# A change to a kernel

A Trainium2 kernel in raw Bass. Each change is traced through the code before it is run; then its result is given, and at the end why.

## The inputs

From the reference program:

~~~python
D_MODEL = 1024
BATCH = 1
SEQ = 1024
DEPTH = 1
DEC_BATCH = 8
DEC_SEQ = 4
PAST_LEN = 1024
PAGE_SIZE = 128
N_META = 16
CONV_WIDTH = 512
CONV_K = 3
N_HEADS = 8
QK_NOPE = 64
QK_ROPE = 32
QK_HEAD = QK_NOPE + QK_ROPE
V_HEAD = 64
Q_LORA = 384
KV_LORA = 256
ROPE_THETA = 10000.0
ATTN_SCALE = QK_HEAD ** -0.5
NEG_INF = -1e30
Q_BLOCK = 128
PEER_HEADS = 8
PEER_NKEYS = 128
PEER_EXPERTS = PEER_NKEYS * PEER_NKEYS
PEER_QDIM = 256
PEER_HALF = PEER_QDIM // 2
PEER_TOPK = 16
PEER_BLOCK = 256
EPS = 1e-6
IN_WIDTHS = (CONV_WIDTH, CONV_WIDTH, CONV_WIDTH, Q_LORA, KV_LORA, QK_ROPE, D_MODEL, D_MODEL)
IN_TOTAL = sum(IN_WIDTHS)
IN_OFFSETS = np.cumsum(IN_WIDTHS)[:-1].tolist()
kernel_name = 'mla_shortconv_peer_hybrid'
~~~

The reference program's inputs, by name, type and shape:

~~~text
x_prompt: float32 [1, 1024, 1024]
x_sample: float32 [8, 4, 1024]
cache_ckv: float32 [1, 80, 128, 256]
cache_krope: float32 [1, 80, 128, 32]
state_conv: float32 [1, 8, 2, 512]
page_table: int32 [8, 8]
meta_tokens: float32 [16, 1024]
norm_mix: float32 [1, 1024]
w_in: float32 [1, 1024, 4256]
conv_w: float32 [1, 3, 512]
w_conv_out: float32 [1, 512, 1024]
g_q_lat: float32 [1, 384]
w_uq: float32 [1, 384, 8, 96]
g_q_nope: float32 [1, 64]
g_q_rope: float32 [1, 32]
g_kv_lat: float32 [1, 256]
g_k_rope: float32 [1, 32]
w_uk: float32 [1, 256, 8, 64]
w_uv: float32 [1, 256, 8, 64]
g_k_nope: float32 [1, 64]
w_attn_out: float32 [1, 512, 1024]
w_mix_out: float32 [1, 1024, 1024]
norm_ffn: float32 [1, 1024]
w_peer_q: float32 [1, 1024, 2048]
peer_sub_keys: float32 [1, 2, 8, 128, 128]
peer_u: float32 [1, 16384, 1024]
peer_v: float32 [1, 16384, 1024]
~~~

## The kernel

This version passes the check below. Parts that the changes do not touch are left out, as marked.

~~~python
from contextlib import ExitStack
import numpy as np
import concourse.bass as bass
from concourse import mybir
F32 = mybir.dt.float32
F32R = mybir.dt.float32r
BF16 = mybir.dt.bfloat16
U32 = mybir.dt.uint32
I32 = mybir.dt.int32
ALU = mybir.AluOpType
ACT = mybir.ActivationFunctionType
AX = mybir.AxisListType
P = 128
D = 1024
KD = D // P
META, SEQ = 16, 1024
NSEQ, DSEQ = 8, 4
NS = NSEQ * DSEQ
T = META + SEQ + NS
KEYS = META + SEQ
TQ = SEQ + NS
CW = 512
CT = CW // P
QL, KVL, ROPE, NOPE, VH, NH = 384, 256, 32, 64, 64, 8
QT, KT = QL // P, KVL // P
HD = NOPE + ROPE
SCALE = float(HD) ** -0.5
PAST, PAGE = 1024, 128
NPG = PAST // PAGE
SK = PAST + DSEQ
# ... lines 31 to 47 stand in the diff
C_R32 = C_KV + P
C_ID = C_R32 + P
C_SEL = C_ID + P
C_MASK = C_SEL + 4 * NS
C_SMASK = C_MASK + P + META
C_IOTA = C_SMASK + DSEQ
# ... lines 54 to 60 stand in the diff
        self.arrived = [ctx.enter_context(nc.semaphore(f"{name}_in{s}")) for s in range(2)]
        self.sources = sources
# ... lines 63 to 69 stand in the diff
        G = sb("gain", [P, KD])
        SQ = sb("sq", [P, 2, T])
        RT = sb("root", [P, T])
        SS = ctx.enter_context(nc.psum_tensor(tag + "ss", [P, 3, 512], F32))
        gain_in, sq_ready, sq_used, root_ready, inv_ready, h_ready = (
            sem(n) for n in ("gain_in", "sq_ready", "sq_used", "root_ready", "inv_ready", "h_ready"))
        x_in = [sem(f"x_in{k}") for k in range(KD // 2)] if x_dram is not None else None
        block = ctx.enter_context(nc.Block())
        @block.sync
        def _(sp):
            if x_dram is not None:
                for k in range(KD):
# ... lines 82 to 91 stand in the diff
                if x_dram is not None:
                    act.wait_ge(x_in[k // 2], 32)
                if k >= 2:
                    act.wait_ge(sq_used, k - 1)
                act.activation(SQ[:, k % 2, :], X[:, k, :], ACT.Square).then_inc(sq_ready, 1)
            act.wait_ge(sq_used, KD)
            for c, (a, n) in enumerate(CHUNKS):
                act.activation(RT[:, a:a + n], SS[:, c, 0:n], ACT.Sqrt,
                               bias=K[:, C_EPS:C_EPS + 1]).then_inc(root_ready, 1)
        @block.tensor
        def _(pe):
            for k in range(KD):
                pe.wait_ge(sq_ready, k + 1)
                for c, (a, n) in enumerate(CHUNKS):
                    mm = pe.matmul(SS[:, c, 0:n], K[:, C_MEAN:C_MEAN + P], SQ[:, k % 2, a:a + n],
                                   start=(k == 0), stop=(k == KD - 1))
                mm.then_inc(sq_used, 1)
        @block.vector
        def _(dve):
            for c, (a, n) in enumerate(CHUNKS):
                dve.wait_ge(root_ready, c + 1)
                dve.reciprocal(RT[:, a:a + n], RT[:, a:a + n]).then_inc(inv_ready, 1)
            dve.wait_ge(inv_ready, 3)
            dve.wait_ge(gain_in, 16)
            for k in range(KD):
                dve.scalar_tensor_tensor(H[:, k, :], X[:, k, :], G[:, k:k + 1], RT[:],
                                         ALU.mult, ALU.mult).then_inc(h_ready, 1)
            dve.wait_ge(h_ready, KD)
def conv_stage(nc, H, YC, weights, ahead, d):
    with ExitStack() as ctx:
        sb = lambda n, s, dt=F32: ctx.enter_context(nc.sbuf_tensor("cv_" + n, s, dt))
        sem = lambda n: ctx.enter_context(nc.semaphore("cv_" + n))
        W, w_in = weights.tile, weights.arrived
# ... lines 125 to 128 left out
        Y = sb("y", [P, TQ])
# ... lines 130 to 133 left out
        PS = ctx.enter_context(nc.psum_tensor("cv_ps", [P, 2, 3, 512], F32))
        small_in, proj, copied, u_part, chan_done, step, stored = (
            sem(n) for n in ("small_in", "proj", "copied", "u_part", "chan_done", "step", "stored"))
        block = ctx.enter_context(nc.Block())
# ... lines 138 to 178 left out
        def _(dve):
# ... lines 180 to 182 left out
            with dve.Fori(0, CT // 2) as o:
                for s in range(2):
# ... lines 185 to 205 left out
                    ys = Y[:, SEQ:TQ].rearrange("p (s q) -> p s q", q=DSEQ)
# ... lines 207 to 218 left out
def rope(dve, out, x, swapped, CS, a, n, step, at, rows=slice(0, P)):
# ... lines 220 to 226 left out
def latent_stage(nc, H, K, CQ, CKV, KR, CS, weights, ahead, out_kept, d):
    with ExitStack() as ctx:
        sb = lambda n, s, dt=F32: ctx.enter_context(nc.sbuf_tensor("lt_" + n, s, dt))
        sem = lambda n: ctx.enter_context(nc.semaphore("lt_" + n))
        NB = QT + KT + 1
        W, w_in = weights.tile, weights.arrived
        SQ = sb("sq", [P, 2, T])
        RT = sb("root", [P, 3, T])
        G = sb("gains", [P, NB])
        SW = sb("swap", [P, T])
        PS = ctx.enter_context(nc.psum_tensor("lt_ps", [P, 3, 512], F32))
# ... lines 238 to 240 left out
        block = ctx.enter_context(nc.Block())
        dst = [CQ[:, i, :] for i in range(QT)] + [CKV[:, i, :] for i in range(KT)] + [KR[:, :]]
        first = {0: 0, 1: 0, 2: 0, 3: 1, 4: 1, 5: 2}
        last = {2: 0, 4: 1, 5: 2}
        mean = [C_ONES, C_KV, C_R32]
        @block.sync
        def _(sp):
            sp.dma_start(G[:], d["g_lat"]).then_inc(small_in, 16)
            sp.dma_start(CS[:], d["cossin"]).then_inc(small_in, 16)
            ahead.load(sp)
            for b in range(2, NB):
                sp.wait_ge(proj, b - 1)
                sp.dma_start(W[:, b % 2], d["w_lat"][b]).then_inc(w_in[b % 2], 16)
            sp.wait_ge(step, 13)
            sp.dma_start(d["o_ckv"], CKV[:]).then_inc(out_kept, 16)
            sp.dma_start(d["o_kr"], KR[0:ROPE, :]).then_inc(out_kept, 16)
# ... lines 257 to 317 left out
def known(x):
    return isinstance(x, int)
def query_stage(nc, K, CQ, CKV, KR, CS, QABS, QRS, weights, out_kept, d):
    with ExitStack() as ctx:
        sb = lambda n, s, dt=F32: ctx.enter_context(nc.sbuf_tensor("qr_" + n, s, dt))
        sem = lambda n: ctx.enter_context(nc.semaphore("qr_" + n))
        WQ, WK = 0, QT * HD
        W, w_in = weights.tile, weights.arrived
        WUT = sb("wukT", [NOPE, NH, KVL])
        G = sb("gains", [P, 2])
        S = sb("spread", [ROWS, NJ * HD])
# ... lines 329 to 336 left out
        PS = ctx.enter_context(nc.psum_tensor("qr_ps", [P, 8, 512], F32))
        SUMS, SPREAD, ABS = 3, 5, 7
        stored = [sem(f"stored{s}") for s in range(2)]
        small_in, spread_in, raw, sq, ss, root, inv, spread, normed, step, ready, qabs = (
            sem(n) for n in ("small_in", "spread_in", "raw", "sq", "ss", "root", "inv", "spread", "normed", "step", "ready", "qabs"))
        block = ctx.enter_context(nc.Block())
# ... lines 343 to 479 left out
        sb = lambda n, s, dt=F32: ctx.enter_context(nc.sbuf_tensor("pr_" + n, s, dt))
        sem = lambda n: ctx.enter_context(nc.semaphore("pr_" + n))
# ... lines 482 to 492 left out
        AT = sb("at", [P, NH // 2, P])
        PS = ctx.enter_context(nc.psum_tensor("pr_ps", [P, 8, 512], F32))
        BASE, SIDE, TURN, OUT = (0, 2), 4, 5, 7
        qk_in = [sem(f"qk_in{s}") for s in range(2)]
        (w_in, rope_in, side, side_set, step, score, negmax, probs, inv, turned, pt_act, pt_dve, pv, oset, stored) = (
            sem(n) for n in ("w_in", "rope_in", "side", "side_set", "step", "score", "negmax", "probs", "inv",
                             "turned", "pt_act", "pt_dve", "pv", "oset", "stored"))
        block = ctx.enter_context(nc.Block())
# ... lines 501 to 504 left out
        before = lambda i: sum(groups(j) for j in range(i))
# ... lines 506 to 530 left out
            def load(h, s):
                if not known(h) or h >= 2:
                    sp.wait_ge(score, (h - 1) * NQ)
                hd = bass.ds(h, 1)
                sp.dma_start(Q[:, s, :], d["s_q"][hd].rearrange("o p n -> (o p) n")).then_inc(qk_in[s], 16)
                sp.dma_start(KH[0:NOPE, s, :], d["s_k"][hd].rearrange("o p n -> (o p) n")).then_inc(qk_in[s], 16)
# ... lines 537 to 703 left out
    def __init__(self, nc, ctx, d):
        sb = lambda n, s, dt=F32: ctx.enter_context(nc.sbuf_tensor("ch_" + n, s, dt))
        sem = lambda n: ctx.enter_context(nc.semaphore("ch_" + n))
        self.d = d
        self.PTB = sb("pages", [1, NSEQ * NPG], I32)
        self.C = sb("c", [P, 2, NPG, KVL])
        self.R = sb("r", [P, 2, NPG, ROPE])
        self.WK = sb("wuk", [P, KT, NH * NOPE])
        self.tbl_in, self.w_in = sem("tbl_in"), sem("w_in")
        self.page_in = [sem(f"page_in{s}") for s in range(2)]
# ... lines 714 to 721 left out
    def load(self, sp):
        sp.dma_start(self.PTB[:], self.d["pages"]).then_inc(self.tbl_in, 16)
        sp.wait_ge(self.tbl_in, 16)
        self.load_sequence(sp, 0, 0)
        sp.dma_start(self.WK[:], self.d["w_uk"]).then_inc(self.w_in, 16)
        self.load_sequence(sp, 1, 1)
def decode_stage(nc, K, CKV, KR, QABS, QRS, cached, ahead, d):
    with ExitStack() as ctx:
        sb = lambda n, s, dt=F32: ctx.enter_context(nc.sbuf_tensor("dc_" + n, s, dt))
        sem = lambda n: ctx.enter_context(nc.semaphore("dc_" + n))
        C, R, WK, page_in, w_in = cached.C, cached.R, cached.WK, cached.page_in, cached.w_in
# ... lines 733 to 746 left out
        PS = ctx.enter_context(nc.psum_tensor("dc_ps", [P, 8, 512], F32))
# ... lines 748 to 751 left out
        block = ctx.enter_context(nc.Block())
        CK = [(0, 344), (344, 344), (688, SK - 688)]
        NC = len(CK)
        TB = 6
# ... lines 756 to 770 left out
        def _(sp):
            sp.dma_start(WV[:], d["w_uv"]).then_inc(wv_in, 16)
            ahead.load(sp)
            with sp.Fori(1, NSEQ // 2) as o:
                for s in range(2):
                    sp.wait_ge(ol, o * 2 + s - 1)
                    cached.load_sequence(sp, o * 2 + s, s)
            sp.wait_ge(av, 2)
            sp.dma_start(d["s_attn"][:, :, SEQ:TQ].rearrange("h p n -> p h n"), AS[:]).then_inc(stored, 16)
            sp.wait_ge(stored, 16)
# ... lines 781 to 965 left out
def merge_stage(nc, H, YC, M, weights, ahead, d):
    with ExitStack() as ctx:
        sb = lambda n, s, dt=F32: ctx.enter_context(nc.sbuf_tensor("mg_" + n, s, dt))
        sem = lambda n: ctx.enter_context(nc.semaphore("mg_" + n))
        W, w_in = weights.tile, weights.arrived
        A = sb("a", [P, CT, TQ])
        S = sb("s", [P, 2, 2, 352])
        PS = ctx.enter_context(nc.psum_tensor("mg_ps", [P, 2, 4, 512], F32))
        a_in, proj, gates, step, done = (sem(n) for n in ("a_in", "proj", "gates", "step", "done"))
        block = ctx.enter_context(nc.Block())
        @block.sync
        def _(sp):
            for k in range(CT):
                sp.dma_start(A[:, k, :], d["s_attn"][2 * k:2 * k + 2].rearrange("a p n -> (a p) n")
                             ).then_inc(a_in, 16)
            ahead.load(sp)
            with sp.Fori(0, KD // 2 - 1) as o:
                for s in range(2):
                    sp.wait_ge(proj, o * 6 + 3 * (s + 1))
                    sp.dma_start(W[:, s], d["w_merge"][bass.ds(o * 2 + s + 2, 1)].rearrange("o p b n -> (o p) b n")
                                 ).then_inc(w_in[s], 16)
# ... lines 987 to 1004 left out
        def _(act):
            with act.Fori(0, KD // 2) as o:
                for g in range(6):
                    act.wait_ge(proj, o * 6 + g + 1)
                    act.wait_ge(done, o * 6 + max(g, 1))
                    n = 352
                    act.activation(S[:, g % 2, :, :], PS[:, g % 2, 0:2, 0:n], ACT.Sigmoid).then_inc(gates, 1)
        @block.vector
        def _(dve):
            dve.sem_inc(done, 1)
            with dve.Fori(0, KD // 2) as o:
                for g in range(6):
# ... lines 1017 to 1022 left out
                    dve.tensor_tensor(out, S[:, g % 2, 0, :], S[:, g % 2, 1, :], ALU.add).then_inc(done, 1)
def mix_stage(nc, X, M, weights, d):
    with ExitStack() as ctx:
        sem = lambda n: ctx.enter_context(nc.semaphore("mx_" + n))
        W, w_in = weights.tile, weights.arrived
        PS = ctx.enter_context(nc.psum_tensor("mx_ps", [P, 6, 512], F32))
        proj, done = sem("proj"), sem("done")
        block = ctx.enter_context(nc.Block())
        @block.sync
        def _(sp):
            with sp.Fori(0, KD // 2 - 1) as o:
                for s in range(2):
                    sp.wait_ge(proj, o * 6 + 3 * (s + 1))
                    sp.dma_start(W[:, s], d["w_mix"][bass.ds(o * 2 + s + 2, 1)].rearrange("o p b n -> (o p) b n")
                                 ).then_inc(w_in[s], 16)
        @block.tensor
        def _(pe):
            with pe.Fori(0, KD // 2) as o:
                for s in range(2):
                    pe.wait_ge(w_in[s], (o + 1) * 16)
                    if s == 0:
                        pe.wait_ge(done, o * 6 + 1)
                    for c, (a, n) in enumerate(QCH):
                        for k in range(KD):
                            mm = pe.matmul(PS[:, 3 * s + c, 0:n], W[:, s, k, :], M[:, k, a:a + n],
                                           start=(k == 0), stop=(k == KD - 1))
                        mm.then_inc(proj, 1)
        @block.vector
        def _(dve):
            dve.sem_inc(done, 1)
            with dve.Fori(0, KD // 2) as o:
                for g in range(6):
                    a, n = QCH[g % 3]
# ... lines 1056 to 1062 stand in the diff
        W, w_in = weights.tile, weights.arrived
        QS = sb("q", [P, TQ])
        S = sb("s", [P, 2, NP, NK])
        S2 = sb("s2", [P, NP, NK])
        TV = sb("tv", [P, 2, 2, NP, TOPK])
        TI = sb("ti", [P, 2, 2, NP, TOPK], U32)
# ... lines 1069 to 1075 left out
        PI = sb("ranks", [P, 2, NP, TOPK], U32)
        PF = sb("ranksf", [P, 2, NP, TOPK], BF16)
        IO = sb("iota", [P, TOPK, TOPK], BF16)
# ... lines 1079 to 1081 left out
        PS = ctx.enter_context(nc.psum_tensor("tk_ps", [P, 3, 512], F32))
        (proj, qset, score, sset, cleared, half, cand, ifset, pair, eq, picked, expo, done) = (
            sem(n) for n in ("proj", "qset", "score", "sset", "cleared", "half", "cand", "ifset", "pair", "eq",
                             "picked", "expo", "done"))
        block = ctx.enter_context(nc.Block())
        known = lambda x: isinstance(x, int)
        HALF, PAIR = 5, 8
        @block.sync
        def _(sp):
            with sp.Fori(0, PH - 1) as h:
                for s in range(2):
# ... lines 1093 to 1099 stand in the diff
            with pe.Fori(0, PH) as h:
                for s in range(2):
                    q = h * 2 + s
                    pe.wait_ge(w_in[s], h * 16 + 16)
# ... lines 1104 to 1117 left out
        def _(act):
            def copies(q, s):
# ... lines 1120 to 1125 left out
                act.wait_ge(half, q * HALF + 3)
# ... lines 1127 to 1131 left out
            def indices(h, slot):
                act.wait_ge(half, (h * 2 + 4) * HALF)
                if not known(h) or h:
                    act.wait_ge(picked, h * 2)
                act.activation(IF[:].rearrange("p c t k -> p (c t k)"),
                               TI[:, slot].rearrange("p c t k -> p (c t k)"), ACT.Copy).then_inc(ifset, 1)
# ... lines 1138 to 1185 left out
        def _(dve):
# ... lines 1187 to 1212 left out
            def pairs(h):
# ... lines 1214 to 1242 left out
                dve.tensor_copy(PF[:], PI[:]).then_inc(pair, 1)
                dve.wait_ge(pair, at + 8)
# ... lines 1245 to 1247 left out
                for c in range(2):
                    dve.tensor_tensor(EQ[:, c], PF[:, c].unsqueeze(2).to_broadcast(full),
                                      IO[:].unsqueeze(1).to_broadcast(full), ALU.is_equal).then_inc(eq, 1)
            def finish(h):
                out = lambda i: SEL[:, :, i, bass.ds(h, 1), :].rearrange("p t a k -> p t (a k)")
                dve.wait_ge(expo, h + 1)
                dve.tensor_reduce(SM[:], BW[:], AX.X, ALU.add).then_inc(done, 1)
# ... lines 1255 to 1268 left out
            dve.memset(S[:, :, NP - 1, :], 0.0).then_inc(cleared, 1)
# ... lines 1270 to 1272 left out
            dve.sem_inc(half, 2 * HALF)
# ... lines 1274 to 1277 left out
                head(o * 2, 0)
                head(o * 2 + 1, 1)
            pairs(PH - 2)
            search(PH * 2 - 1, 1, 1)
# ... lines 1282 to 1619 stand in the diff
        with ExitStack() as trunk:
            K = trunk.enter_context(nc.sbuf_tensor("K", [P, C_ALL], F32))
            SEL = trunk.enter_context(nc.sbuf_tensor("SEL", [P, NP, 3, PH, TOPK], F32))
            const_in = trunk.enter_context(nc.semaphore("const_in"))
            with nc.Block() as block:
                @block.sync
                def _(sp):
                    sp.dma_start(K[:], d["const"]).then_inc(const_in, 16)
                    sp.wait_ge(const_in, 16)
            with ExitStack() as normed:
                H = normed.enter_context(nc.sbuf_tensor("H", [P, KD, T], F32))
                with ExitStack() as mid:
# ... lines 1632 to 1634 left out
                    CKV = mid.enter_context(nc.sbuf_tensor("CKV", [P, KT, T], F32))
                    KR = mid.enter_context(nc.sbuf_tensor("KR", [P, T], F32))
                    with ExitStack() as heads:
                        CQ = heads.enter_context(nc.sbuf_tensor("CQ", [P, QT, T], F32))
                        CS = heads.enter_context(nc.sbuf_tensor("CS", [P, 2, T], F32))
                        out_kept = heads.enter_context(nc.semaphore("out_kept"))
# ... lines 1641 to 1652 left out
                        cached = Cached(nc, pages, d)
                        prompt_stage(nc, K, CKV, KR, cached, d)
                        decode_stage(nc, K, CKV, KR, QABS, QRS, cached, w_merge, d)
                    w_mix = Ahead(nc, mid, "w_mix", [P, 2, KD, P], d["w_mix"])
# ... lines 1657 to 1672 stand in the diff
    K[:, C_ONES:C_ONES + P] = 1
    K[:, C_MEAN:C_MEAN + P] = 1 / D
    K[:, C_KV:C_KV + P] = 1 / KVL
    K[:, C_R32:C_R32 + P] = (r[:, None] // ROPE == r[None] // ROPE) / ROPE
    spread = np.zeros((ROWS, NJ * HD), np.float32)
# ... lines 1678 to 1681 left out
    K[:, C_ID:C_ID + P] = np.eye(P)
    for f in range(4):
        K[:, C_SEL + f * NS:C_SEL + (f + 1) * NS] = ((2 * f + r[:, None] // NOPE) == np.arange(NS)[None] // DSEQ) / NOPE
    K[:, C_MASK:C_MASK + P + META] = np.where(np.arange(P + META)[None] <= r[:, None] + META, 0, NEG)
# ... lines 1686 to 1691 stand in the diff
    c, s = np.cos(ang).astype(np.float32), np.sin(ang).astype(np.float32)
    cs = np.stack([np.tile(np.concatenate([c, c]), (4, 1)), np.tile(np.concatenate([-s, s]), (4, 1))], 1)
    return K, np.ascontiguousarray(cs), spread
def kernel(**inputs):
# ... lines 1696 to 1698 left out
    K, cs, spread = constants()
    tiles = lambda w: w.reshape(-1, P, w.shape[1]).transpose(1, 0, 2)
# ... lines 1701 to 1709 left out
    uq, uk, uv = a["w_uq"][0], a["w_uk"][0], a["w_uv"][0]
    per_head = lambda w: w.reshape(-1, P, NH, w.shape[-1]).transpose(2, 1, 0, 3).reshape(NH, P, -1)
    feeds = {
# ... lines 1713 to 1721 left out
        "w_lat": np.concatenate([blocks(wQ), blocks(wKV), blocks(np.tile(wKR, (1, 4)))]),
        "g_lat": np.concatenate([cols(a["g_q_lat"][0]), cols(a["g_kv_lat"][0]),
                                 np.tile(a["g_k_rope"][0], 4)[:, None]], 1),
# ... lines 1725 to 1730 left out
        "cache": a["cache_ckv"][0],
        "krope": a["cache_krope"][0],
        "w_merge": np.concatenate([blocks(wGC), blocks(wGA), blocks(a["w_conv_out"][0]),
                                   blocks(a["w_attn_out"][0])], 2),
# ... lines 1735 to 1742 stand in the diff
    for name, x in feeds.items():
# ... lines 1744 to 1750 stand in the diff
    s_attn = nc.dram_tensor("s_attn", (NH, VH, TQ), F32)
# ... lines 1752 to 1764 stand in the diff
        y[:SEQ].reshape(1, SEQ, D), y[SEQ:].reshape(NSEQ, DSEQ, D),
        ckv[:KEYS].reshape(1, 1, KEYS, KVL), kr[:KEYS].reshape(1, 1, KEYS, ROPE),
        r["o_convp"].transpose(2, 1, 0).reshape(1, 1, 2, CW),
        ckv[KEYS:].reshape(1, NSEQ, DSEQ, KVL), kr[KEYS:].reshape(1, NSEQ, DSEQ, ROPE),
        r["o_convs"].transpose(2, 3, 1, 0).reshape(1, NSEQ, 2, CW),
    )
~~~

## The check

Each version is built for the chip and then run in the instruction-level simulator with its race detector on. The run must end, and the outputs must be finite and agree with the reference within bounds. A version can fail by a data race, a semaphore race, a deadlock, NaN or inf, wrong values, a read of memory that it has not written, or a refusal by the build. The simulator fills memory that was never written with NaN and refuses most reads of bytes that still belong to an earlier tile. The race detector takes semaphore waits and drains, with what follows from them, as order. Queue order serves between TensorE's matmuls and transposes, except in the row-tile case below; on another engine it does not order a compute instruction's write after an earlier compute instruction's read, whatever the distance. It also counts as data races, when nothing orders them, two engines on one PSUM bank and 32-partition quadrant, reads included; two matmuls from different row tiles of one tiling mode into one bank and quadrant; and two Pool instructions in which different Q7 cores both read or both write the same 16 partitions, the cores being counted from each operand's start partition. A wait on an engine's compute instruction covers its earlier compute instructions. Most reads of SBUF or PSUM bytes last written under another tensor's name are refused, padding included.

## Change 1, to the kernel above

~~~diff
--- before.py
+++ after.py
@@ -31,17 +31,13 @@
 NEG = -1e30
 PH, NK, TOPK = 8, 128, 16
 HC = PH * 2
-TT = 96
-NT = TQ // TT
 PICK = PH * TOPK
 EPS = 1e-6
 CHUNKS = [(0, 360), (360, 360), (720, 352)]
 QCH = [(0, 352), (352, 352), (704, 352)]
-GRP = 2
 NP = -(-TQ // P)
 LAST = TQ - (NP - 1) * P
 BANKS = [(0, 4), (4, 4), (8, NP - 8)]
-TILES = [(0, 4), (4, 4), (8, NT - 8)]
 C_ONES = 0
 C_MEAN = C_ONES + P
 C_KV = C_MEAN + P
@@ -54,7 +50,8 @@
 C_EPS = C_IOTA + P
 NJ, ROWS = 6, 9
 C_SUM = C_EPS + 1
-C_ALL = C_SUM + NJ * ROWS
+C_ID4 = C_SUM + NJ * ROWS
+C_ALL = C_ID4 + NS
 class Ahead:
     def __init__(self, nc, ctx, name, shape, sources):
         self.tile = ctx.enter_context(nc.sbuf_tensor(name, shape, F32))
@@ -63,7 +60,7 @@
     def load(self, sp):
         for s in range(2):
             sp.dma_start(self.tile[:, s], self.sources[s]).then_inc(self.arrived[s], 16)
-def norm_stage(nc, tag, X, H, K, g_dram, ahead, x_dram=None, h_dram=None, h_kept=None):
+def norm_stage(nc, tag, X, H, K, g_dram, ahead, x_dram=None):
     with ExitStack() as ctx:
         sb = lambda n, s, d=F32: ctx.enter_context(nc.sbuf_tensor(tag + n, s, d))
         sem = lambda n: ctx.enter_context(nc.semaphore(tag + n))
@@ -82,10 +79,6 @@
                     sp.dma_start(X[:, k, :], x_dram[:, k, :]).then_inc(x_in[k // 2], 16)
             sp.dma_start(G[:], g_dram).then_inc(gain_in, 16)
             ahead.load(sp)
-            if h_dram is not None:
-                for k in range(KD):
-                    sp.wait_ge(h_ready, k + 1)
-                    sp.dma_start(h_dram[:, k, :], H[:, k, META:T]).then_inc(h_kept, 16)
         @block.scalar
         def _(act):
             for k in range(KD):
@@ -1056,7 +1049,7 @@
                     x = X[:, bass.ds(o * 2 + g // 3, 1), META + a:META + a + n].rearrange("p a n -> p (a n)")
                     dve.wait_ge(proj, o * 6 + g + 1)
                     dve.tensor_tensor(x, PS[:, g, 0:n], x, ALU.add).then_inc(done, 1)
-def topk_stage(nc, K, H, SEL, weights, h_kept, d):
+def topk_stage(nc, K, H, SEL, weights, d):
     with ExitStack() as ctx:
         sb = lambda n, s, dt=F32: ctx.enter_context(nc.sbuf_tensor("tk_" + n, s, dt))
         sem = lambda n: ctx.enter_context(nc.semaphore("tk_" + n))
@@ -1093,7 +1086,6 @@
                     sp.wait_ge(score, h * 2 + s + 2)
                     sp.dma_start(W[:, s], d["w_peer"][bass.ds(h * 2 + s + 2, 1)].rearrange("o p b n -> (o p) b n")
                                  ).then_inc(w_in[s], 16)
-            sp.wait_ge(h_kept, 16 * KD)
         @block.tensor
         def _(pe):
             pe.sem_inc(score, 1)
@@ -1282,338 +1274,155 @@
             finish(PH - 2)
             pairs(PH - 1)
             finish(PH - 1)
-def route_stage(nc, K, SEL, d):
+RING, PAIRED, DIAGS = 12, 2, 4
+def gather_stage(nc, K, X, H, SEL, d):
     with ExitStack() as ctx:
-        sb = lambda n, s, dt=F32: ctx.enter_context(nc.sbuf_tensor("rt_" + n, s, dt))
-        sem = lambda n: ctx.enter_context(nc.semaphore("rt_" + n))
-        TR = sb("tr", [P, TQ])
-        TI = sb("ti", [P, 2, TQ], BF16)
-        TB = 8
-        TP = 5
-        NBT = TT // TB
-        SL = 3
-        IO = sb("iota", [P, NK, TB], BF16)
-        M1 = sb("mark1", [P, SL, NK, TB], BF16)
-        M2 = sb("mark2", [P, SL, NK, TB], BF16)
-        O1 = sb("one1", [P, SL, TB, NK])
-        OG = sb("one2g", [P, SL, TB, NK])
-        STG = sb("stage", [P, 2, NK, TT])
-        PS = ctx.enter_context(nc.psum_tensor("rt_ps", [P, 2 * SL, 512], F32))
-        stored = [sem(f"stored{s}") for s in range(2)]
-        turned, tr, ranks, mark1, mark2, one1, one2, one2v, gm, gset = (
-            sem(n) for n in ("turned", "tr", "ranks", "mark1", "mark2", "one1", "one2", "one2v", "gm", "gset"))
+        sb = lambda n, s, dt=F32: ctx.enter_context(nc.sbuf_tensor("ga_" + n, s, dt))
+        sem = lambda n: ctx.enter_context(nc.semaphore("ga_" + n))
+        UV = sb("uv", [P, RING, 2 * D])
+        IDX = sb("idx", [P, NP, PICK], U32)
+        G8 = sb("g8", [P, PICK // 4])
+        I8 = sb("idx8", [P, PICK // 4], U32)
+        A = sb("a", [P, 2, PICK])
+        GE = sb("ge", [P, 2, PICK])
+        W = sb("w", [P, 2, PICK])
+        DG = sb("diag", [P, DIAGS, P])
+        H4 = sb("h4", [P, KD, P])
+        YS = sb("ys", [P, 2, D])
+        HP = ctx.enter_context(nc.psum_tensor("ga_h", [P, 2, D], F32))
+        Y = ctx.enter_context(nc.psum_tensor("ga_y", [P, 2, D], F32))
+        landed = [sem(f"landed{r}") for r in range(RING)]
+        stored = [sem(f"stored{r}") for r in range(2)]
+        ranked, spread, fourfold, turned, dot, gelu, weighed, diag, used, copied = (
+            sem(n) for n in ("ranked", "spread", "fourfold", "turned", "dot", "gelu", "weighed", "diag", "used", "copied"))
         block = ctx.enter_context(nc.Block())
-        def tiles(eng, tile):
-            with eng.Fori(0, NT // 2) as o:
-                tile(o * 2, 0, o)
-                tile(o * 2 + 1, 1, o)
-            for t in range(NT // 2 * 2, NT):
-                tile(t, t % 2, t // 2)
+        picks = lambda t: PICK if t < NP - 1 else PICK // 4
+        tokens = lambda t: P if t < NP - 1 else LAST
+        unit = lambda t, c: t * PICK + c
+        UNITS = unit(NP - 1, picks(NP - 1))
+        pairs = lambda t: picks(t) // PAIRED
+        pair = lambda t, b: t * (PICK // PAIRED) + b
         @block.sync
         def _(sp):
-            for s in range(2):
-                sp.sem_inc(stored[s], 16)
-            def tile(t, s, o):
-                sp.wait_ge(gset, t * NBT + NBT + SL)
-                dst = d["s_route"][t] if isinstance(t, int) else \
-                    d["s_route"][bass.ds(t, 1)].rearrange("o p n -> (o p) n")
-                sp.dma_start(dst, STG[:, s].rearrange("p a b -> p (a b)")).then_inc(stored[s], 16)
-            tiles(sp, tile)
-            sp.wait_ge(stored[0], 16 * (NT - NT // 2 + 1))
-            sp.wait_ge(stored[1], 16 * (NT // 2 + 1))
+            for t in range(NP):
+                sp.wait_ge(copied, t + 1)
+                m = tokens(t)
+                sp.dma_start(d["o_y"][t * P:t * P + m, :], YS[0:m, t % 2, :]).then_inc(stored[t % 2], 16)
+            sp.wait_ge(stored[0], 16 * ((NP + 1) // 2))
+            sp.wait_ge(stored[1], 16 * (NP // 2))
+        @block.gpsimd
+        def _(pool):
+            for t in range(NP):
+                if t == 0:
+                    pool.wait_ge(ranked, 1)
+                if t == NP - 1:
+                    pool.wait_ge(spread, 8)
+                for c in range(picks(t)):
+                    u = unit(t, c)
+                    if u >= RING:
+                        pool.wait_ge(used, u - RING + 1)
+                    which = IDX[:, t, c:c + 1] if t < NP - 1 else I8[:, c:c + 1]
+                    pool.indirect_dma_start(
+                        UV[:, u % RING, :], None, d["uv"], bass.IndirectOffsetOnAxis(ap=which, axis=0)
+                    ).then_inc(landed[u % RING], 16)
         @block.tensor
         def _(pe):
-            pe.sem_inc(gm, SL)
-            for i in range(3):
-                for c, (t0, n) in enumerate(BANKS):
-                    if 3 * i + c >= 3:
-                        pe.wait_ge(tr, 3 * i + c - 2)
-                    for t in range(t0, t0 + n):
-                        m = P if t < NP - 1 else LAST
-                        mm = pe.transpose(PS[:, c, (t - t0) * P:(t - t0) * P + m],
-                                          SEL[0:m, t, i].rearrange("p h k -> p (h k)"), K[0:m, C_ID:C_ID + m])
-                    mm.then_inc(turned, 1)
-            def tile(t, slot, o):
-                with pe.Fori(0, NBT // SL) as b:
-                    for i in range(SL):
-                        n, s = t * NBT + b * SL + i, i
-                        pe.wait_ge(one1, n + 1 + SL)
-                        pe.wait_ge(one2, n + 1 + SL)
-                        pe.wait_ge(one2v, n + 1)
-                        pe.wait_ge(gset, n + 1)
-                        for j in range(TB):
-                            mm = pe.matmul(PS[:, 2 * s + j // 4, (j % 4) * NK:(j % 4 + 1) * NK], O1[:, s, j, :],
-                                           OG[:, s, j, :], start=True, stop=True, skip_group_check=True)
-                        mm.then_inc(gm, 1)
-            tiles(pe, tile)
+            def turn(t):
+                if t >= 2:
+                    pe.wait_ge(dot, unit(t - 1, 0))
+                    pe.wait_ge(copied, t - 1)
+                if t == NP - 1:
+                    pe.wait_ge(fourfold, KD)
+                at = META + t * P
+                for k in range(KD):
+                    h = H[:, k, at:at + P] if t < NP - 1 else H4[:, k, :]
+                    mm = pe.transpose(HP[:, t % 2, k * P:(k + 1) * P], h, K[:, C_ID:C_ID + P])
+                mm.then_inc(turned, 1)
+                m = tokens(t)
+                for k in range(KD):
+                    pe.matmul(Y[0:m, t % 2, k * P:(k + 1) * P], X[:, k, at:at + m], K[:, C_ID:C_ID + P],
+                              start=(k % 4 == 0), stop=False, skip_group_check=True)
+            turn(0)
+            for t in range(NP):
+                m = tokens(t)
+                for c in range(picks(t)):
+                    u = unit(t, c)
+                    if c == 16 and t + 1 < NP:
+                        turn(t + 1)
+                    pe.wait_ge(diag, u + 1)
+                    for half in range(2):
+                        mm = pe.matmul(Y[0:m, t % 2, half * 512:(half + 1) * 512], DG[:, u % DIAGS, 0:m],
+                                       UV[:, u % RING, D + half * 512:D + (half + 1) * 512],
+                                       start=False, stop=(c == picks(t) - 1), skip_group_check=True)
+                    mm.then_inc(used, 1)
         @block.scalar
         def _(act):
-            act.sem_inc(gset, SL)
-            act.sem_inc(one1, SL)
-            for i in range(3):
-                for c, (t0, n) in enumerate(BANKS):
-                    act.wait_ge(turned, 3 * i + c + 1)
-                    m = min(n * P, TQ - t0 * P)
-                    out = TI[:, i] if i < 2 else TR[:]
-                    act.activation(out[:, t0 * P:t0 * P + m], PS[:, c, 0:m], ACT.Copy).then_inc(tr, 1)
-            def widen(n, s):
-                act.wait_ge(mark1, n + 1)
-                act.wait_ge(gm, n + 1)
-                act.activation(O1[:, s], M1[:, s].rearrange("p i t -> p t i"), ACT.Copy).then_inc(one1, 1)
-            def keep(slot, n, b, i):
-                act.wait_ge(gm, n + 1 + SL)
-                s = 2 * i
-                act.activation(STG[:, slot, :, bass.ds((b * SL + i) * TB, TB)].rearrange("p i t -> p t i"),
-                               PS[:, s:s + 2, :].rearrange("p c (t i) -> p (c t) i", i=NK), ACT.Copy
-                               ).then_inc(gset, 1)
-            def tile(t, slot, o):
-                act.wait_ge(stored[slot], o * 16 + 16)
-                whole = NBT // SL - (known(t) and t == NT - 1)
-                with act.Fori(0, whole) as b:
-                    for i in range(SL):
-                        n, s = t * NBT + b * SL + i, i
-                        widen(n + 2, (s + 2) % SL)
-                        keep(slot, n, b, i)
-                if whole < NBT // SL:
-                    for i in range(SL):
-                        n = (NT - 1) * NBT + whole * SL + i
-                        if i + 2 < SL:
-                            widen(n + 2, i + 2)
-                        keep(slot, n, whole, i)
-            widen(0, 0)
-            widen(1, 1)
-            tiles(act, tile)
-        def weigh(eng, t, b, i, first, last):
-            s = i
-            w = TR[:, bass.ds(t * TT + (b * SL + i) * TB + first, last - first)].unsqueeze(2)
-            return eng.tensor_tensor(OG[:, s, first:last], M2[:, s, :, first:last].rearrange("p i t -> p t i"),
-                                     w.to_broadcast([P, last - first, NK]), ALU.mult)
-        @block.gpsimd
-        def _(pool):
-            def tile(t, slot, o):
-                with pool.Fori(0, NBT // SL) as b:
-                    for i in range(SL):
-                        n, s = t * NBT + b * SL + i, i
-                        pool.wait_ge(mark2, n + 1)
-                        pool.wait_ge(gm, n + 1)
-                        weigh(pool, t, b, i, 0, TP).then_inc(one2, 1)
-            pool.sem_inc(one2, SL)
-            tiles(pool, tile)
+            def diagonals(t, b):
+                act.wait_ge(weighed, pair(t, b) + 1)
+                m = tokens(t)
+                at = C_ID if t < NP - 1 else C_ID4
+                for i in range(PAIRED):
+                    c = b * PAIRED + i
+                    u = unit(t, c)
+                    if u >= DIAGS:
+                        act.wait_ge(used, u - DIAGS + 1)
+                    act.activation(DG[:, u % DIAGS, 0:m], K[:, at:at + m], ACT.Copy, scale=W[:, t % 2, c:c + 1]
+                                   ).then_inc(diag, 1)
+            def keep(t):
+                act.wait_ge(used, unit(t, picks(t)))
+                if t >= 2:
+                    act.wait_ge(stored[t % 2], 16 * (t // 2))
+                m = tokens(t)
+                act.activation(YS[0:m, t % 2, :], Y[0:m, t % 2, :], ACT.Copy).then_inc(copied, 1)
+            for k in range(KD):
+                act.activation(H4[:, k, :].rearrange("p (j n) -> p j n", n=LAST),
+                               H[:, k, META + SEQ:T].unsqueeze(1).to_broadcast([P, 4, LAST]), ACT.Copy
+                               ).then_inc(fourfold, 1)
+            for t in range(NP):
+                for b in range(pairs(t)):
+                    c = b * PAIRED
+                    act.wait_ge(dot, unit(t, c + PAIRED))
+                    act.activation(GE[:, t % 2, c:c + PAIRED], A[:, t % 2, c:c + PAIRED], ACT.Gelu
+                                   ).then_inc(gelu, 1)
+                    if b:
+                        diagonals(t, b - 1)
+                    elif t:
+                        diagonals(t - 1, pairs(t - 1) - 1)
+                    if b == 4 and t:
+                        keep(t - 1)
+            diagonals(NP - 1, pairs(NP - 1) - 1)
+            keep(NP - 1)
         @block.vector
         def _(dve):
-            def tile(t, slot, o):
-                with dve.Fori(0, NBT // SL) as b:
-                    for i in range(SL):
-                        n, s = t * NBT + b * SL + i, i
-                        pick = lambda half: TI[:, half, bass.ds(t * TT + (b * SL + i) * TB, TB)].unsqueeze(1
-                                                          ).to_broadcast([P, NK, TB])
-                        dve.wait_ge(one2, n + 1)
-                        dve.tensor_tensor(M2[:, s], IO[:], pick(1), ALU.is_equal).then_inc(mark2, 1)
-                        dve.wait_ge(one1, n + 1)
-                        dve.tensor_tensor(M1[:, s], IO[:], pick(0), ALU.is_equal).then_inc(mark1, 1)
-                        dve.wait_ge(mark2, n + 1)
-                        dve.wait_ge(gm, n + 1)
-                        weigh(dve, t, b, i, TP, TB).then_inc(one2v, 1)
-            dve.tensor_copy(IO[:], K[:, C_IOTA:C_IOTA + NK].unsqueeze(2).to_broadcast([P, NK, TB])).then_inc(ranks, 1)
-            dve.wait_ge(ranks, 1)
-            dve.wait_ge(tr, 9)
-            tiles(dve, tile)
-class Experts:
-    def __init__(self, nc, ctx, d):
-        sb = lambda n, s: ctx.enter_context(nc.sbuf_tensor("xp_" + n, s, F32))
-        sem = lambda n: ctx.enter_context(nc.semaphore("xp_" + n))
-        self.d = d
-        self.UR = sb("u", [P, 2, KD * P])
-        self.VR = sb("v", [P, D])
-        self.R = sb("r", [P, NT, GRP, TT])
-        self.u_in = [sem(f"u_in{s}") for s in range(2)]
-        self.v_in, self.r_in = sem("v_in"), sem("r_in")
-    def load_u(self, sp, n, slot):
-        u = self.d["u"]
-        src = u[n] if known(n) else u[bass.ds(n, 1)].rearrange("o p m -> (o p) m")
-        sp.dma_start(self.UR[:, slot, :], src).then_inc(self.u_in[slot], 16)
-    def load_v(self, sp, n):
-        sp.dma_start(self.VR[:], self.d["v"][:, bass.ds(n * D, D)]).then_inc(self.v_in, 16)
-    def load_r(self, sp, g):
-        sp.dma_start(self.R[:].rearrange("p t g n -> p t (g n)"),
-                     self.d["s_route4"][:, :, bass.ds(g * (GRP * TT), GRP * TT)]).then_inc(self.r_in, 16)
-    def load(self, sp):
-        self.load_r(sp, 0)
-        self.load_v(sp, 0)
-def split_stage(nc, HH, HL, ahead, d):
-    with ExitStack() as ctx:
-        S = ctx.enter_context(nc.sbuf_tensor("sp_s", [P, 3, TQ], F32))
-        s_in = [ctx.enter_context(nc.semaphore(f"sp_in{i}")) for i in range(3)]
-        high, low = (ctx.enter_context(nc.semaphore("sp_" + n)) for n in ("high", "low"))
-        block = ctx.enter_context(nc.Block())
-        @block.sync
-        def _(sp):
-            for s in range(2):
-                ahead.load_u(sp, s, s)
-            for k in range(KD):
-                if k >= 3:
-                    sp.wait_ge(low, k - 2)
-                sp.dma_start(S[:, k % 3, :], d["s_h"][:, k, :]).then_inc(s_in[k % 3], 16)
-            ahead.load(sp)
-        @block.scalar
-        def _(act):
-            for k in range(KD):
-                act.wait_ge(s_in[k % 3], 16 * (k // 3 + 1))
-                act.activation(HH[:, k, :], S[:, k % 3, :], ACT.Copy).then_inc(high, 1)
-        @block.vector
-        def _(dve):
-            for k in range(KD):
-                dve.wait_ge(high, k + 1)
-                dve.tensor_tensor(HL[:, k, :], S[:, k % 3, :], HH[:, k, :].bitcast(F32), ALU.subtract
-                                  ).then_inc(low, 1)
-            dve.wait_ge(low, KD)
-def expert_stage(nc, X, HH, HL, experts, d):
-    with ExitStack() as ctx:
-        sb = lambda n, s, dt=F32: ctx.enter_context(nc.sbuf_tensor("ex_" + n, s, dt))
-        sem = lambda n: ctx.enter_context(nc.semaphore("ex_" + n))
-        UR, VR, R = experts.UR, experts.VR, experts.R
-        u_in, v_in, r_in = experts.u_in, experts.v_in, experts.r_in
-        UH = sb("uh", [P, 2, KD * P], F32R)
-        UL = sb("ul", [P, 2, KD * P], F32R)
-        VHI = sb("vh", [P, 2, GRP, D], F32R)
-        VLO = sb("vl", [P, 2, GRP, D], F32R)
-        WH = sb("wh", [P, 2, GRP, TQ], F32R)
-        WL = sb("wl", [P, 2, GRP, TQ], F32R)
-        G = sb("g", [P, 2, 4 * TT])
-        WR = sb("wr", [P, 4 * TT])
-        PA = ctx.enter_context(nc.psum_tensor("ex_pa", [P, 3, 512], F32))
-        PO = ctx.enter_context(nc.psum_tensor("ex_po", [P, 4, 512], F32))
-        u_high, u_set, v_high, v_set, a_mm, gelu, w_mul, w_high, w_set, o_mm, o_free, stored = (
-            sem(n) for n in ("u_high", "u_set", "v_high", "v_set", "a_mm", "gelu", "w_mul",
-                             "w_high", "w_set", "o_mm", "o_free", "stored"))
-        block = ctx.enter_context(nc.Block())
-        NG = NK // GRP
-        NC = 3 * GRP
-        NO = 3 * KD
-        CH = [(t * TT, n * TT) for t, n in TILES]
-        known = lambda x: isinstance(x, int)
-        def schedule(eng, first, second):
-            first(0, 0)
-            with eng.Fori(0, NG // 2 - 1) as o:
-                first(o * 2 + 1, 1)
-                second(o * 2, 0)
-                first(o * 2 + 2, 0)
-                second(o * 2 + 1, 1)
-            first(NG - 1, 1)
-            second(NG - 2, 0)
-            second(NG - 1, 1)
-        @block.sync
-        def _(sp):
-            def first(g, s):
-                for b in range(GRP):
-                    m = g * GRP + b
-                    if not known(m) or m + 2 < NK:
-                        sp.wait_ge(u_set, m + 1)
-                        experts.load_u(sp, m + 2, b)
-                    if not known(m) or m + 1 < NK:
-                        sp.wait_ge(v_set, m + 1)
-                        experts.load_v(sp, m + 1)
-                if not known(g) or g + 1 < NG:
-                    sp.wait_ge(w_mul, (g + 1) * NC)
-                    experts.load_r(sp, g + 1)
-            schedule(sp, first, lambda g, s: None)
-            sp.wait_ge(o_free, NG * NO + 4)
-            sp.dma_start(d["o_y"], X[:, :, META:T]).then_inc(stored, 16)
-            sp.wait_ge(stored, 16)
-        @block.tensor
-        def _(pe):
-            def first(g, s):
-                for b in range(GRP):
-                    pe.wait_ge(u_set, g * GRP + b + 1)
-                    for c, (a, n) in enumerate(CH):
-                        j = 3 * b + c
-                        if not known(g) or g * NC + j >= 3:
-                            pe.wait_ge(gelu, g * NC + j - 2)
-                        for k in range(KD):
-                            u = slice(k * P, (k + 1) * P)
-                            for i, (l, r) in enumerate(((UH, HH), (UH, HL), (UL, HH))):
-                                mm = pe.matmul(PA[:, c, 0:n], l[:, b, u], r[:, k, a:a + n],
-                                               start=(k == 0 and i == 0), stop=(k == KD - 1 and i == 2))
-                        mm.then_inc(a_mm, 1)
-            def second(g, s):
-                pe.wait_ge(w_set, (g + 1) * NC)
-                pe.wait_ge(v_set, (g + 1) * GRP)
-                for j in range(NO):
-                    k, (a, n) = j // 3, CH[j % 3]
-                    pe.wait_ge(o_free, g * NO + j + 1)
-                    for b in range(GRP):
-                        for i, (l, r) in enumerate(((VHI, WH), (VHI, WL), (VLO, WH))):
-                            mm = pe.matmul(PO[:, j % 4, 0:n], l[:, s, b, k * P:(k + 1) * P], r[:, s, b, a:a + n],
-                                           start=(b == 0 and i == 0), stop=(b == GRP - 1 and i == 2))
-                    mm.then_inc(o_mm, 1)
-            schedule(pe, first, second)
-        @block.scalar
-        def _(act):
-            def high_u(n, slot):
-                act.wait_ge(u_in[slot], (n // 2 + 1) * 16 if known(n) else (n - slot) * 8 + 16)
-                if not known(n) or n >= 2:
-                    act.wait_ge(a_mm, n * 3 - 3)
-                act.activation(UH[:, slot, :], UR[:, slot, :], ACT.Copy).then_inc(u_high, 1)
-            def first(g, s):
-                for b in range(GRP):
-                    m = g * GRP + b
-                    if not known(m) or m + 1 < NK:
-                        high_u(m + 1, 1 - b)
-                    for c, (a, n) in enumerate(CH):
-                        j = 3 * b + c
-                        act.wait_ge(a_mm, g * NC + j + 1)
-                        if not known(g) or g * NC + j >= 2:
-                            act.wait_ge(w_mul, g * NC + j - 1)
-                        act.activation(G[:, j % 2, 0:n], PA[:, c, 0:n], ACT.Gelu).then_inc(gelu, 1)
-                        if c == 0:
-                            act.wait_ge(v_in, m * 16 + 16)
-                            if not known(g) or g >= 2:
-                                act.wait_ge(o_mm, g * NO - NO)
-                            act.activation(VHI[:, s, b, :], VR[:], ACT.Copy).then_inc(v_high, 1)
-            high_u(0, 0)
-            schedule(act, first, lambda g, s: None)
-        @block.vector
-        def _(dve):
-            def low_u(n, slot):
-                dve.wait_ge(u_high, n + 1)
-                dve.tensor_tensor(UL[:, slot, :], UR[:, slot, :], UH[:, slot, :].bitcast(F32), ALU.subtract
-                                  ).then_inc(u_set, 1)
-            def first(g, s):
-                for b in range(GRP):
-                    m = g * GRP + b
-                    if not known(m) or m + 1 < NK:
-                        low_u(m + 1, 1 - b)
-                    if b == 0:
-                        dve.wait_ge(r_in, g * 16 + 16)
-                        if not known(g) or g >= 2:
-                            dve.wait_ge(o_mm, g * NO - NO)
-                    for c, (a, n) in enumerate(CH):
-                        j = g * NC + 3 * b + c
-                        t, nt = TILES[c]
-                        v3 = lambda x: x.rearrange("p (t n) -> p t n", n=TT)
-                        dve.wait_ge(gelu, j + 1)
-                        if not known(j) or j >= 1:
-                            dve.wait_ge(w_set, j)
-                        dve.tensor_tensor(v3(WR[:, 0:n]), v3(G[:, (3 * b + c) % 2, 0:n]), R[:, t:t + nt, b, :],
-                                          ALU.mult).then_inc(w_mul, 1)
-                        dve.wait_ge(w_mul, j + 1)
-                        dve.tensor_copy(WH[:, s, b, a:a + n], WR[:, 0:n]).then_inc(w_high, 1)
-                        dve.wait_ge(w_high, j + 1)
-                        dve.tensor_tensor(WL[:, s, b, a:a + n], WR[:, 0:n], WH[:, s, b, a:a + n].bitcast(F32),
-                                          ALU.subtract).then_inc(w_set, 1)
-                        if c == 0:
-                            dve.wait_ge(v_high, m + 1)
-                            dve.tensor_tensor(VLO[:, s, b, :], VR[:], VHI[:, s, b, :].bitcast(F32), ALU.subtract
-                                              ).then_inc(v_set, 1)
-            def second(g, s):
-                for j in range(NO):
-                    k, (a, n) = j // 3, CH[j % 3]
-                    x = X[:, k, META + a:META + a + n]
-                    dve.wait_ge(o_mm, g * NO + j + 1)
-                    dve.tensor_tensor(x, PO[:, j % 4, 0:n], x, ALU.add).then_inc(o_free, 1)
-            dve.sem_inc(o_free, 4)
-            low_u(0, 0)
-            schedule(dve, first, second)
+            def weigh(t, b):
+                c = b * PAIRED
+                dve.wait_ge(gelu, pair(t, b) + 1)
+                g = SEL[:, t, 2].rearrange("p h k -> p (h k)") if t < NP - 1 else G8[:]
+                dve.tensor_tensor(W[:, t % 2, c:c + PAIRED], GE[:, t % 2, c:c + PAIRED], g[:, c:c + PAIRED],
+                                  ALU.mult).then_inc(weighed, 1)
+            flat = lambda i: SEL[:, :, i].rearrange("p t h k -> p t (h k)")
+            dve.scalar_tensor_tensor(IDX[:], flat(0), float(NK), flat(1), ALU.mult, ALU.add).then_inc(ranked, 1)
+            dve.wait_ge(ranked, 1)
+            for j in range(4):
+                r, c = slice(j * LAST, (j + 1) * LAST), slice(j * PICK // 4, (j + 1) * PICK // 4)
+                dve.tensor_copy(I8[r, :], IDX[0:LAST, NP - 1, c]).then_inc(spread, 1)
+                dve.tensor_copy(G8[r, :], SEL[0:LAST, NP - 1, 2].rearrange("p h k -> p (h k)")[:, c]
+                                ).then_inc(spread, 1)
+            dve.wait_ge(spread, 8)
+            for t in range(NP):
+                dve.wait_ge(turned, t + 1)
+                for b in range(pairs(t)):
+                    for c in range(b * PAIRED, (b + 1) * PAIRED):
+                        u = unit(t, c)
+                        dve.wait_ge(landed[u % RING], 16 * (u // RING + 1))
+                        dve.tensor_tensor_reduce(UV[:, u % RING, 0:D], UV[:, u % RING, 0:D], HP[:, t % 2, :],
+                                                 1.0, 0.0, ALU.mult, ALU.add, A[:, t % 2, c:c + 1]
+                                                 ).then_inc(dot, 1)
+                    if b:
+                        weigh(t, b - 1)
+                    elif t:
+                        weigh(t - 1, pairs(t - 1) - 1)
+            weigh(NP - 1, pairs(NP - 1) - 1)
 def build(nc, d):
     with ExitStack() as ctx:
         X = ctx.enter_context(nc.sbuf_tensor("X", [P, KD, T], F32))
@@ -1657,16 +1466,11 @@
                     M = mid.enter_context(nc.sbuf_tensor("M", [P, KD, TQ], F32))
                     merge_stage(nc, H, YC, M, w_merge, w_mix, d)
                     mix_stage(nc, X, M, w_mix, d)
-                h_kept = normed.enter_context(nc.semaphore("h_kept"))
-                w_peer = Ahead(nc, normed, "w_peer", [P, 2, KD + 1, P], d["w_peer"])
-                norm_stage(nc, "n2_", X, H, K, d["g_ffn"], w_peer, h_dram=d["s_h"], h_kept=h_kept)
-                topk_stage(nc, K, H, SEL, w_peer, h_kept, d)
-            route_stage(nc, K, SEL, d)
-        HH = ctx.enter_context(nc.sbuf_tensor("HH", [P, KD, TQ], F32R))
-        HL = ctx.enter_context(nc.sbuf_tensor("HL", [P, KD, TQ], F32R))
-        experts = Experts(nc, ctx, d)
-        split_stage(nc, HH, HL, experts, d)
-        expert_stage(nc, X, HH, HL, experts, d)
+                with ExitStack() as ffn:
+                    w_peer = Ahead(nc, ffn, "w_peer", [P, 2, KD + 1, P], d["w_peer"])
+                    norm_stage(nc, "n2_", X, H, K, d["g_ffn"], w_peer)
+                    topk_stage(nc, K, H, SEL, w_peer, d)
+                gather_stage(nc, K, X, H, SEL, d)
 def constants():
     K = np.zeros((P, C_ALL), np.float32)
     r = np.arange(P)
@@ -1686,6 +1490,7 @@
     K[:NS, C_SMASK:C_SMASK + DSEQ] = np.where(np.arange(DSEQ)[None] <= np.arange(NS)[:, None] % DSEQ, 0, NEG)
     K[:, C_IOTA:C_IOTA + P] = r[None]
     K[:, C_EPS] = EPS
+    K[:, C_ID4:C_ID4 + NS] = r[:, None] % NS == np.arange(NS)[None]
     pos = np.concatenate([np.arange(KEYS), np.tile(PAST + np.arange(DSEQ), NSEQ)]).astype(np.float32)
     freq = np.float32(10000.0) ** (-np.arange(0, ROPE, 2, dtype=np.float32) / np.float32(ROPE))
     ang = pos[None, :] * freq[:, None]
@@ -1735,8 +1540,7 @@
         "w_mix": blocks(a["w_mix_out"][0]),
         "w_peer": np.concatenate([blocks(a["w_peer_q"][0]), a["peer_sub_keys"][0].transpose(1, 0, 3, 2).reshape(
             HC, P, 1, NK)], 2),
-        "u": a["peer_u"][0].reshape(NK, NK, KD, P).transpose(1, 3, 2, 0).reshape(NK, P, KD * P),
-        "v": a["peer_v"][0].reshape(NK, NK * D),
+        "uv": np.concatenate([a["peer_u"][0], a["peer_v"][0]], 1),
     }
     nc = bacc.Bacc("TRN2", target_bir_lowering=False, num_devices=1)
     arrays, d = {}, {}
@@ -1744,7 +1548,7 @@
         x = np.ascontiguousarray(x)
         arrays["in_" + name] = x
         d[name] = nc.dram_tensor("in_" + name, x.shape, mybir.dt.from_np(x.dtype), kind="ExternalInput").ap()
-    outs = {"o_y": (P, KD, TQ), "o_ckv": (P, KT, T), "o_kr": (ROPE, T), "o_convp": (P, CT, 2),
+    outs = {"o_y": (TQ, D), "o_ckv": (P, KT, T), "o_kr": (ROPE, T), "o_convp": (P, CT, 2),
             "o_convs": (P, CT, NSEQ, 2)}
     for name, shape in outs.items():
         d[name] = nc.dram_tensor(name, shape, F32, kind="ExternalOutput").ap()
@@ -1752,13 +1556,9 @@
     d["s_attn"] = s_attn.ap()
     d["s_q"] = nc.dram_tensor("s_q", (NH, HD, SEQ), F32).ap()
     d["s_k"] = nc.dram_tensor("s_k", (NH, NOPE, KEYS), F32).ap()
-    d["s_h"] = nc.dram_tensor("s_h", (P, KD, TQ), F32).ap()
-    s_route = nc.dram_tensor("s_route", (NT, P, NK * TT), F32)
-    d["s_route"] = s_route.ap()
-    d["s_route4"] = s_route.ap().rearrange("t p n -> p t n")
     build(nc, d)
     r = run_bass_kernel_spmd(nc, [arrays], core_ids=[0]).results[0]
-    y = r["o_y"].transpose(2, 1, 0).reshape(TQ, D)
+    y = r["o_y"]
     ckv = r["o_ckv"].transpose(2, 1, 0).reshape(T, KVL)
     kr = r["o_kr"].T
     return (
~~~

### Trace

1. The hunks, in order.
 - Constants `TT`, `NT`, `GRP` and `TILES` go. `C_ID4` adds 32 columns to `K`.
 - `norm_stage` loses the store of `H` to `s_h`. `topk_stage` loses `sp.wait_ge(h_kept, 16 * KD)`.
 - `route_stage`, `Experts`, `split_stage` and `expert_stage` go.
 - `gather_stage` arrives: a 12-slot ring `UV` filled by indirect DMA, `IDX`/`I8`/`G8`, `A`/`GE`/`W`, diagonals `DG`, `H4`, `YS`, PSUM `HP` and `Y`, 24 semaphores.
 - `build` runs it inside `normed`, after `ffn` closes.
 - `K` gets the fourfold identity. `uv` replaces `u` and `v`. `o_y` becomes `(TQ, D)` and the host transpose goes.

2. Sizes. TQ = 1056, NP = 9, LAST = 32, PICK = 128. `picks` is 128 for t = 0..7 and 32 for t = 8, so UNITS = 1056, and `pairs` is 64 or 16.

3. PSUM. `HP` and `Y` are each 2 × 1024 fp32, 8 KiB, so 16 KiB in all: `HP` slots on banks 0-1 and 2-3, `Y` slots on 4-5 and 6-7. Exactly full.

4. SBUF per partition:
 - X 34304, H 34304, SEL 13824: 82432.
 - C_ALL = 1099 + 32 = 1131 words: 4524, padded 4544; running total 86976.
 - UV 98304, IDX 4608, G8 and I8 256: 190144.
 - A, GE, W 3072; DG 2048; H4 4096; YS 8192: 207552.

 The Trainium skill's SBUF page gives about 208 KiB usable. It fits, with about 5,200 to spare. `w_peer` and `mid` are closed by then, since `ffn` and `mid` end before the call.

5. Removed waits. Does something still need `h_kept`? Its only incrementer and only waiter both went. `s_h`, `s_route` and the split tensors have no remaining printed user. `known` is still module-level, and `RING, PAIRED, DIAGS` are set before the function.

6. Indices. The old route made `O1` (from `pick(0)`) stationary, so partition = first rank and column = second; old `u` was `reshape(NK, NK, ...)` with the second rank as block. Expert = first·128 + second. The new `flat(0), float(NK), flat(1), ALU.mult, ALU.add` matches. At most 16383, exact in fp32 and as U32.
 The operation also reads SEL rows 32..127 of tile 8, which the old `SEL[0:m, t, i]` skipped. Are they written? `out` in `finish` is `SEL[:, :, i, ...]`, all partitions and tiles, and `dve.memset(S[:, :, NP - 1, :], 0.0)` covers the padded scores. The stores through `out` are left out; that view's extent covers the padding. Those rows of `IDX` never reach a gather: tile 8 uses `I8`, copied from `IDX[0:LAST]`.

7. Tile 8 folding. `I8[32j+n, c] = IDX[n, 8, 32j+c]`, `G8` likewise, and `H4` repeats the 32 tokens four times, so partition 32j+n has token n. `C_ID4` is r%32 == n, so `DG[:, :, 0:32]` sums the four j into row n. All 128 picks are used. Copies start on 32-partition boundaries with one input each, so the two-input quadrant hazard of the Trainium skill's VectorE page does not arise. `spread` reaches 8, which both Pool and Vector wait for.

8. Ring. For u = 12 Pool waits `used` ≥ 1, meaning PE has finished unit 0. Has Vector also finished with slot 0, which it overwrites with the product? PE's unit 0 waited `diag` 1, ACT waited `weighed` 1, and `weigh(0,0)` follows the dots of units 0..3 on Vector. A wait covers earlier instructions, so yes. Last: u = 1055, slot 11, waits `used` ≥ 1044, unit 1043. `landed[11]` must reach 16·88; units 11, 23, ..., 1055 are 88. Only one gather per slot semaphore is in flight. PE's read of the second half of the slot follows `landed` through Vector and `diag`.

9. The dot. One input is SBUF `UV`, one PSUM `HP`, so the limit of one PSUM input is kept. The product goes exactly over in0, fp32; the accumulator goes to `A[:, t%2, c:c+1]`. `HP` spans two banks, as did the old ACT read `PS[:, s:s + 2, :]`. The builder's exact signature for `tensor_tensor_reduce` is not shown, so it carries a little doubt.

10. `HP` reuse. `turn(2)` waits `dot` ≥ unit(1,0) = 128, all reads of tile 0 in slot 0. `turn(8)` waits 896, all reads through tile 6, and `fourfold` 8. While PE writes one slot Vector reads the other, on different banks. `turned` is on the last transpose, which covers the seven before it.

11. `Y` accumulation. For k = 0 and 4 `start` clears a bank's bits; k = 1..3 and 5..7 find clear bits in fresh columns and overwrite, as the Trainium skill's PSUM page states. Later `start=False` matmuls add. The interleaved `turn(t + 1)` touches the other slot's banks only. `X[:, k, at:at+m]` against the identity gives the residual by token. For m = 32 only quadrant 0 is written and read.

12. `Y` reuse. `turn(t+1)` writes the slot of tile t-1 and waits `copied` ≥ t, that is `keep(0..t-1)`. `keep(t-1)` waits `used` ≥ unit(t-1, 128). ACT's read is therefore ordered against PE on both sides.

13. Could PE at c = 16 of tile t and ACT stall each other? `keep(t-1)` comes at b = 4 of tile t, after `diagonals(t, 3)`, units c = 6 and 7. Unit 7 needs `used` through c = 3, which PE does before c = 16. ACT also needs dots through c = 9, and those need `turned` ≥ t+1, done in the previous tile. Tile 8 has 16 pairs, so b = 4 occurs. No cycle.

14. Pipeline. The dots of pair b need gathers whose `used` lag is at least five pairs; ACT finishes pair b-1's diagonals after gelu b, and `weigh(t, b-1)` follows dot pair b. The lag is one pair, within 12 slots. Across tiles `weigh(t-1, 63)` follows dots (t,0), and ACT calls `diagonals(t-1, 63)` after gelu (t,0). The tail calls close both queues. No cycle.

15. Reuse of small buffers:
 - `A` slot t%2: Vector writes after its own gelu waits for tile t-2.
 - `GE`: ACT writes after waiting `weighed` for t-2.
 - `W`: Vector writes after gelu (t,b), issued behind `diagonals(t-2, ...)` on ACT; the wait covers it.
 - `DG` slot u%4: ACT waits `used` ≥ u-3, unit u-4.

 Each is closed by a wait, not by queue order.

16. Output. Is `YS` overwritten during a store? `keep(2)` waits `stored[0]` ≥ 16, tile 0's store. Final waits are 80 for tiles 0,2,4,6,8 and 64 for 1,3,5,7; these agree. Rows t·128.. with `META` skipped match `y[:SEQ]` and `y[SEQ:]`.

17. Operands. The indirect DMA's four arguments follow the Bass order, with a `[128,1]` U32 index and `d["uv"]` of (16384, 2048): `u` in columns 0..1023, `v` after, as the dot and matmul read. ACT takes a per-partition pointer as scale. Matmuls are at most 512 fp32 columns, one bank.

18. Weighing. No race, cycle, unwritten read or miscount was found. The riskiest access is the gather rewriting a `UV` slot that Vector and PE both used; `pool.wait_ge(used, u - RING + 1)` closes it through `diag` and `weighed`. What remains is the builder's acceptance of the two new instruction forms and the 5 KiB margin. The forecast is a pass.

Verdict before the run: it passes the check (chance of passing: 82 in 100).

### Result

The version passed the check. It also gave the right result on a Trainium2 chip.

## Why change 1 passed

A near version was refused by the build:

~~~text
AssertionError: matmul: the stationary operand (lhsT) lowers to [[8576, 128], [0, 4], [1, 32]], which must be a [K, M] pattern with exactly one free dimension (got 3 dims including the partition dim); slice or rearrange lhsT so its free dims merge (the compiler back end: "RHS AP can only have one free dimension")
  line 1465, in build: gather_stage(nc, K, X, H, SEL, d)
  line 1327, in gather_stage: @block.tensor
  line 1348, in _: turn(t + 1)
  line 1336, in turn: mm = pe.transpose(HP[:, t % 2, k * P:(k + 1) * P], h, K[:, C_ID:C_ID + P])
~~~

From that version to this one (the hunks that bear on the fault; 2 others are left out):

~~~diff
--- before.py
+++ after.py
@@ -1288,4 +1288,5 @@
         W = sb("w", [P, 2, PICK])
         DG = sb("diag", [P, DIAGS, P])
+        H4 = sb("h4", [P, KD, P])
         YS = sb("ys", [P, 2, D])
         HP = ctx.enter_context(nc.psum_tensor("ga_h", [P, 2, D], F32))
@@ -1293,6 +1294,6 @@
         landed = [sem(f"landed{r}") for r in range(RING)]
         stored = [sem(f"stored{r}") for r in range(2)]
-        ranked, spread, turned, dot, gelu, weighed, diag, used, copied = (
-            sem(n) for n in ("ranked", "spread", "turned", "dot", "gelu", "weighed", "diag", "used", "copied"))
+        ranked, spread, fourfold, turned, dot, gelu, weighed, diag, used, copied = (
+            sem(n) for n in ("ranked", "spread", "fourfold", "turned", "dot", "gelu", "weighed", "diag", "used", "copied"))
         block = ctx.enter_context(nc.Block())
         picks = lambda t: PICK if t < NP - 1 else PICK // 4
@@ -1331,7 +1332,9 @@
                     pe.wait_ge(dot, unit(t - 1, 0))
                     pe.wait_ge(copied, t - 1)
+                if t == NP - 1:
+                    pe.wait_ge(fourfold, KD)
                 at = META + t * P
                 for k in range(KD):
-                    h = H[:, k, at:at + P] if t < NP - 1 else                         H[:, k, at:at + LAST].unsqueeze(1).to_broadcast([P, 4, LAST])
+                    h = H[:, k, at:at + P] if t < NP - 1 else H4[:, k, :]
                     mm = pe.transpose(HP[:, t % 2, k * P:(k + 1) * P], h, K[:, C_ID:C_ID + P])
                 mm.then_inc(turned, 1)
@@ -1372,4 +1375,8 @@
                 m = tokens(t)
                 act.activation(YS[0:m, t % 2, :], Y[0:m, t % 2, :], ACT.Copy).then_inc(copied, 1)
+            for k in range(KD):
+                act.activation(H4[:, k, :].rearrange("p (j n) -> p j n", n=LAST),
+                               H[:, k, META + SEQ:T].unsqueeze(1).to_broadcast([P, 4, LAST]), ACT.Copy
+                               ).then_inc(fourfold, 1)
             for t in range(NP):
                 for b in range(pairs(t)):
~~~

The easiest place to break was tile 8, whose 32 tokens must be repeated four times to fill 128 partitions. The transpose in `turn` takes its data as the stationary operand. The near version passed `H[:, k, at:at + LAST].unsqueeze(1).to_broadcast([P, 4, LAST])` there. The message prints it as `[[8576, 128], [0, 4], [1, 32]]`: 8576 = 8 × 1072 is one row of `H`, and the step-0 dimension cannot merge with the 32 columns. The rule comes from the message: lhsT must be a [K, M] pattern with exactly one free dimension.

The passing version lets ScalarE read the same broadcast and write `H4` densely, eight times. `H4[:, k, :]` then has one free dimension of 128. `pe.wait_ge(fourfold, KD)` holds the tile-8 transposes until all eight copies are done; every copy increments `fourfold`, so PE reads `H4` only when it is complete. Nothing rewrites it later. Tiles 0 to 7 pass contiguous slices of `H` with one free dimension.

The near version was refused at build, so its remaining code was not run.

The trace in hindsight. The forecast was right. Steps 7 and 10 cover the folded layout of `H4` and the `fourfold` wait of 8, but step 17, on operands, checks the gather, the activation scale and the matmul width and leaves out the transpose's stationary operand, the form the near version was refused for. So that build risk was passed over, not closed. The counts agree: 24 semaphores, 207552 bytes, 88 gathers on slot 11, final waits 80 and 64. Step 6 rested partly on left-out stores in `finish`, step 9 on an unseen signature for `tensor_tensor_reduce`. The pass settles that the build accepts that form, the indirect DMA and the space.

To carry over. When a change feeds a repeated or broadcast view to a TensorE transpose, check that the stationary operand lowers to exactly one free dimension; if a dense copy replaces the view, check that TensorE waits for every write of it.
